# A change to a kernel

A Trainium2 kernel in raw Bass. Each change is traced through the code before it is run; then its result is given, and at the end why.

## The inputs

From the reference program:

~~~python
D_MODEL = 1024
BATCH = 1
SEQ = 512
DEPTH = 1
HEAD_DIM = 64
NSA_HEADS = 8
NSA_KV_GROUPS = 2
NSA_GROUP_SIZE = NSA_HEADS // NSA_KV_GROUPS
CMP_BLOCK = 32
CMP_STRIDE = 16
CMP_HIDDEN = 128
SEL_BLOCK = 64
SEL_TOP_N = 16
WINDOW = 512
Q_BLOCK = 128
FORCE_BONUS = 1.0e4
ROPE_THETA = 500000.0
ROPE_DIM = HEAD_DIM // 4
SGU_GROUPS = 4
SGU_CHUNK = 128
SGU_WIDTH = 512
SGU_GROUP_DIM = SGU_WIDTH // SGU_GROUPS
FFN_HIDDEN = -(-(8 * D_MODEL) // (3 * 256)) * 256
Q_WIDTH = NSA_HEADS * HEAD_DIM
KV_WIDTH = NSA_KV_GROUPS * HEAD_DIM
NSA_GATE_WIDTH = 3 * NSA_HEADS
MERGE_GATE_WIDTH = 2 * D_MODEL
IN_PROJ_WIDTH = Q_WIDTH + 6 * KV_WIDTH + NSA_GATE_WIDTH + 2 * SGU_WIDTH + MERGE_GATE_WIDTH
DEEPNORM_ALPHA = (2.0 * DEPTH) ** 0.25
DEEPNORM_BETA = (8.0 * DEPTH) ** -0.25
LN_EPS = 1e-5
NEG_INF = -1e30
kernel_name = "nsa_gmlp_hybrid_deepnorm"
~~~

The reference program's inputs, by name, type and shape:

~~~text
x: float32 [1, 512, 1024]
positions: int32 [1, 512]
w_in: float32 [1, 1024, 4376]
pe_ck: float32 [1, 32, 64]
w_ck1: float32 [1, 2048, 128]
w_ck2: float32 [1, 128, 64]
pe_cv: float32 [1, 32, 64]
w_cv1: float32 [1, 2048, 128]
w_cv2: float32 [1, 128, 64]
ln_sgu_g: float32 [1, 512]
ln_sgu_b: float32 [1, 512]
w_spatial: float32 [1, 4, 128, 128]
b_spatial: float32 [1, 4, 128]
w_branch_nsa: float32 [1, 512, 1024]
w_branch_sgu: float32 [1, 512, 1024]
w_out: float32 [1, 1024, 1024]
ln1_g: float32 [1, 1024]
ln1_b: float32 [1, 1024]
w_ffn_gate: float32 [1, 1024, 2816]
w_ffn_up: float32 [1, 1024, 2816]
w_ffn_down: float32 [1, 2816, 1024]
ln2_g: float32 [1, 1024]
ln2_b: float32 [1, 1024]
~~~

## The kernel

This version passes the check below. Parts that the changes do not touch are left out, as marked.

~~~python
def build_layer(nc, T):
    import math
    from contextlib import ExitStack
    import numpy as np
    import concourse.bass as bass
    from concourse import mybir
    fp32 = mybir.dt.float32
    f32r = mybir.dt.float32r
    i32 = mybir.dt.int32
    ALU = mybir.AluOpType
    ACT = mybir.ActivationFunctionType
    AX = mybir.AxisListType
    ds = bass.ds
    P = 128
    SEQ, D = T["x"].shape[1:]
    MT = SEQ // P
    KD = D // P
    DH = 64
    G, R = 2, 4
    PAIRS = R
    NCB = 31
    NB = 32
    STRIDE, BLOCK = 16, 32
    SG = 512
# ... lines 25 to 35 left out
    C_V = C_U + SG
    C_MERGE = C_V + SG
    U_Q, U_KVA, U_KVB, U_V, U_U = 0, 2, 4, 6, 8
    U_CK, U_MERGE0, U_CV, U_MERGE1 = 10, 11, 12, 13
    U_FILL0 = 14
    N_MERGE = 2 * D // 256
    U_BRANCH = U_FILL0 + N_MERGE - 2
# ... lines 43 to 54 left out
    w_in_d = T["w_in"][0].rearrange("(k p) n -> p k n", p=P)
# ... lines 56 to 71 left out
    with ExitStack() as ctx:
        def sb(name, shape, dt, scope=ctx):
            return scope.enter_context(nc.sbuf_tensor(name, shape, dt))
        def sem(name):
            return ctx.enter_context(nc.semaphore(name))
        stage0 = sb("stage0", [P, 2048], fp32)
# ... lines 78 to 81 left out
        stage = (stage0, stage1)
        wh = sb("wh", [P, 2, 2048], f32r)
        wl = sb("wl", [P, 2, 2048], f32r)
# ... lines 85 to 89 left out
        first = ExitStack()
# ... lines 91 to 106 left out
        obot = sb("obot", [P, PAIRS, P], fp32, first)
        otop = sb("otop", [P, PAIRS, P], fp32, first)
        wtl = sb("wtl", [P, 4, P], f32r, first)
        bsp = sb("bsp", [P, 4], fp32, first)
        cbias = sb("cbias", [P, MT, NB], fp32, first)
        any_block = sb("any_block", [P, MT], fp32, first)
        pos_i = sb("pos_i", [P, MT], i32, first)
        pos_f = sb("pos_f", [P, MT], fp32, first)
        freq = sb("freq", [P, HALF], fp32, first)
        ang = sb("ang", [P, 2, MT, HALF], fp32, first)
        trig = sb("trig", [P, 2, MT, HALF], fp32, first)
        gates = sb("gates", [P, MT, G, R, 3], fp32, first)
# ... lines 119 to 121 left out
        sb("behind_pe_in", [P, 2, P], fp32, first)
        pe_t = sb("pe_t", [P, 2, 16], fp32, first)
        w2 = sb("w2", [P, 3, DH], fp32, first)
        w2h = sb("w2h", [P, 3, DH], f32r, first)
        w2l = sb("w2l", [P, 3, DH], f32r, first)
        hidh = sb("hidh", [P, G * NB], f32r, first)
        hidl = sb("hidl", [P, G * NB], f32r, first)
        hvh = sb("hvh", [P, G, PAIRS, NB], f32r, first)
        hvl = sb("hvl", [P, G, PAIRS, NB], f32r, first)
        nmax = sb("nmax", [P, 2, G], fp32, first)
        rsum = sb("rsum", [P, 2, G], fp32, first)
        rinv = sb("rinv", [P, 2, G], fp32, first)
# ... lines 134 to 139 stand in the diff
        y = sb("y", [P, MT, D], fp32, second)
        lng = sb("lng", [P, 2, D], fp32, second)
        lnb = sb("lnb", [P, 2, D], fp32, second)
        stat = sb("stat", [P, MT, 2, 6], fp32, second)
        mv = sb("mv", [P, MT, 2], fp32, second)
# ... lines 145 to 240 left out
        w_arrived = [sem("w_arrived0"), sem("w_arrived1")]
        w_hi, w_lo, w_used = sem("w_hi"), sem("w_lo"), sem("w_used")
        quarter_hi, quarter_lo = sem("quarter_hi"), sem("quarter_lo")
        x_arrived = [sem(f"x_arrived{k}") for k in range(KD)]
        q_arrived = [sem(f"q_arrived{k}") for k in range(KD)]
# ... lines 246 to 286 left out
        ffn_half, silu_ok, fact_ok = sem("ffn_half"), sem("silu_ok"), sem("fact_ok")
        t_raw, t_hi, t_lo = sem("t_raw"), sem("t_hi"), sem("t_lo")
        mix_s1, mix_s2, mix_s3, mix_s4 = [sem(f"mix_s{k}") for k in range(1, 5)]
        quad_hi, quad_lo = sem("quad_hi"), sem("quad_lo")
        prod_done, prod_copy, prod_read, sum_ok = sem("prod_done"), sem("prod_copy"), sem("prod_read"), sem("sum_ok")
# ... lines 292 to 297 stand in the diff
        STEPS = [(qt, g, pr, br) for qt in TILE_ORDER for g in range(G) for pr in range(2) for br in range(3)]
        N_STEPS = len(STEPS)
        SOFT_STEPS = [a for a in range(N_STEPS) if STEPS[a][3] < 2]
        SOFT = {a: s for s, a in enumerate(SOFT_STEPS)}
        PT_BANKS = [0 if br == 2 else (qt + 2) // 2 for qt, g, pr, br in STEPS]
        PT_BEFORE = [sum(PT_BANKS[:a]) for a in range(N_STEPS + 1)]
        CMP_BANK = ps[:, O0 + 1, 2 * P:3 * P]
        CMP_AT = {(4 if a == 2 else a + 1): a for a in range(N_STEPS) if STEPS[a][2:] == (0, 2)}
        N_FILL = N_MERGE - 2
        PIECES = N_FILL * 2 * KD
        share = [FILL_SHARE[STEPS[i][0] if i < N_STEPS else -1] * FILL_BRANCH[i % 3] for i in range(N_STEPS + 3)]
# ... lines 309 to 320 stand in the diff
            def later(self, ins):
                ins.then_inc(self.s, 1)
                self.n = self.n + 1
            def __call__(self, ins):
                self.later(ins)
                self.eng.wait_ge(self.s, self.n)
        @block.sync
        def _(sp):
            def load(u, slot, parts, lo=None):
# ... lines 330 to 335 stand in the diff
                        for i in range(2)]
            def rows8(d, slot, col):
                s = w8(stage, slot)
                return [(s[:, 4 * i:4 * i + 4, :], d[:, 4 * i:4 * i + 4, ds(col, 256)]) for i in range(2)]
            for k in range(KD):
                sp.dma_start(x_sb[:, :, P * k:P * k + P], x_d[:, :, P * k:P * k + P]).then_inc(x_arrived[k], 16)
                sp.dma_start(w4(stage, k // 4)[:, k % 4, :], w_in_d[:, k, C_Q:C_Q + 512]).then_inc(q_arrived[k], 16)
# ... lines 343 to 349 left out
            for dst, src in smalls:
                sp.dma_start(dst, src, allow_slow_non_contiguous=True).then_inc(small_arrived, 16)
            for kh in range(2):
                load(U_KVA + kh, kh, rows4(w_in_d, kh, kh, C_KVA, 512))
            for kh in range(2):
                load(U_KVB + kh, kh, rows4(w_in_d, kh, kh, C_KVB, N_KVB))
            for u, col in ((U_V, C_V), (U_U, C_U)):
                for kh in range(2):
                    load(u + kh, kh, rows4(w_in_d, kh, kh, col, SG))
            def rows16(d, slot):
                s = w16(stage, slot)
                return [(s[:, 8 * i:8 * i + 8, :], d[:, 8 * i:8 * i + 8, :]) for i in range(2)]
            load(U_CK, 0, rows16(ck1_d, 0))
            load(U_MERGE0, 1, rows8(w_in_d, 1, C_MERGE))
            load(U_CV, 0, rows16(cv1_d, 0))
# ... lines 365 to 375 stand in the diff
            load(U_BRANCH + 3, 1, rows4(sgu_d, 1, 0, 512, 512))
            sp.wait_ge(o_end, PAIRS)
            sp.dma_start(y[:, :, :], x_d).then_inc(x2_arrived, 16)
            with sp.Fori(0, 2) as c:
                for kh in range(2):
                    load(2 * c + U_OUT + kh, kh, rows4(wout_d, kh, kh, 512 * c, 512))
            sp.wait_ge(mg_lo, KD)
            for i, (g_, b_) in enumerate((("ln1_g", "ln1_b"), ("ln2_g", "ln2_b"))):
                sp.dma_start(lng[:, i, :], as_rows(T[g_][0])).then_inc(ln_arrived, 16)
                sp.dma_start(lnb[:, i, :], as_rows(T[b_][0])).then_inc(ln_arrived, 16)
            with sp.Fori(0, FT // 2) as i:
                load(2 * i + U_FFN, 0, rows8(gate_d, 0, 256 * i))
                load(2 * i + U_FFN + 1, 1, rows8(up_d, 1, 256 * i))
            def down(j, slot):
                s = w2d(stage, slot)
                load(U_DOWN + j, slot, [(s[:, f:f + 1, :], down_d[:, ds(2 * j + f, 1), :]) for f in range(2)])
            with sp.Fori(0, N_DOWN // 2) as i:
# ... lines 393 to 396 left out
            for m in range(MT - 1):
                for h in h_ok:
                    sp.wait_ge(h, MT + m + 1)
                sp.dma_start(out_d[:, m, :], y[:, m, :]).then_inc(stored, 16)
            m = MT - 1
            for half in range(2):
                c = slice(512 * half, 512 * half + 512)
                sp.wait_ge(h_ok[half], MT + m + 1)
                sp.dma_start(out_d[:, m, c], y[:, m, c]).then_inc(stored, 16)
            sp.wait_ge(stored, 16 * (MT + 1))
        @block.gpsimd
        def _(pool):
# ... lines 409 to 438 left out
            pool.wait_ge(xt_done, KD)
# ... lines 440 to 471 left out
            pool.tensor_tensor(k[..., HALF:2 * HALF], t[2], t[3], ALU.add).then_inc(roped, 1)
            pool.wait_ge(pe_ok, 1)
            for c, tok in ((0, tok_k), (1, tok_v)):
                step(pool.memset(flat[:, c, :, :, NCB:NB], 0.0))
                pool.wait_ge(tok, 4)
                for g in range(G):
                    src = tok2[:, c, g, :].rearrange("p (n j) -> p j n", j=8)
                    for jh in range(2):
                        step(pool.tensor_tensor(
                            flat[:, c, 8 * jh:8 * jh + 8, g, 0:NCB], src[:, :, jh:jh + NCB],
                            pe_t[:, c, 8 * jh:8 * jh + 8].rearrange("p (j n) -> p j n", n=1).broadcast_to([P, 8, NCB]),
                            ALU.add))
                src = flat[:, c].rearrange("p j g n -> p (j g n)")
                step(pool.tensor_copy(flath[:, c, :], src))
                pool.tensor_tensor(flatl[:, c, :], src, flath[:, c, :].bitcast(fp32),
# ... lines 487 to 489 left out
            pool.wait_ge(w_lo, U_MERGE1 + 1)
            for br, v in ((0, kva[:, :, 3 * P:4 * P]), (1, kvb[:, :, P:2 * P])):
                for g in range(G):
                    src = v[:, :, DH * g:DH * g + DH]
                    hi = v_t[:, br, :, g, g, :]
                    step(pool.tensor_copy(hi, src))
                    pool.tensor_tensor(v_t[:, br, :, g, 1 - g, :], src, hi.bitcast(fp32),
                                       ALU.subtract).then_inc(vs_ok, 1)
            for i in range(N_STEPS + 3):
                if i - 1 in SOFT:
                    a = SOFT[i - 1]
                    n = P * (STEPS[i - 1][0] + 1)
# ... lines 502 to 513 stand in the diff
                    pool.wait_ge(quad_lo, 3 * n - 1)
                pool.tensor_tensor(quads(mix, 0), raw_quads(b, K0, 1), raw_quads(b, K1, 1),
                                   ALU.add).then_inc(mix_s1, 1)
            def mix_third(n, b):
                pool.wait_ge(mix_s4, n + 1)
                pool.tensor_tensor(quads(mix, 3), raw_quads(b, K0, 0), raw_quads(b, K0, 1),
                                   ALU.subtract).then_inc(mix_s3, 1)
            pool.wait_ge(second_neg, 1)
            pool.dma_start(second_l[:, :], stage[1][:, :], accum_op=ALU.add).then_inc(second_in, 16)
            pool.wait_ge(second_in, 16)
            pool.wait_ge(w_hi, U_FFN + 2)
            pool.wait_ge(w_lo, U_FFN + 1)
            pool.memset(scrap[:, :], 0.0).then_inc(w_lo, 1)
# ... lines 527 to 536 left out
        def _(act):
            def split(u, slot, n=2048):
                came, count = arrived(u)
                act.wait_ge(w_arrived[came], count)
                act.wait_ge(w_used, u - 1)
                act.copy(wh[:, slot, 0:n], stage[came][:, 0:n]).then_inc(w_hi, 1)
            def late_split(u, slot):
                act.wait_ge(w_arrived[slot], 16 * (u - slot) + LATE[slot])
                act.wait_ge(w_used, u - 1)
                act.copy(wh[:, slot, :], stage[slot][:, :]).then_inc(w_hi, 1)
            def hi(dst, src):
                return act.copy(dst, src)
            for k in range(KD):
                act.wait_ge(xt_done, k + 1)
                hi(xh[:, k, :], ps[:, 4 + k % 4, :]).then_inc(xt_hi, 1)
                act.wait_ge(q_arrived[k], 16)
                hi(w4(wh, k // 4)[:, k % 4, :], w4(stage, k // 4)[:, k % 4, :]).then_inc(
                    quarter_hi if k % 4 < 3 else w_hi, 1)
            def take_rows(c, dst, n, m):
                act.wait_ge(rows_done, 3 * c + m + 1)
                act.copy(dst[:, m, :], ps[:, m, 0:n]).then_inc(raw_act, 1)
# ... lines 558 to 569 left out
            act.copy(pe_t[:, :, :], ps[:, 7, 0:32].rearrange("p (c j) -> p c j", c=2)).then_inc(pe_ok, 1)
# ... lines 571 to 583 left out
            def operand_hi(t):
                act.wait_ge(tr_done, t + 1)
                bank = ps[:, 4 + t % 4, :]
                if t < 4:
                    for shifted in range(2):
                        for g in range(G):
                            of, to = rows_of(g), rows_of(g ^ shifted)
                            hi(k_t(ath, t - 2, g)[to, :], bank[of, :]).then_inc(op_hi, 1)
                else:
                    for h in range(2):
                        r = rows_of(h)
                        act.mul(q_t((t - 4) // 2)[r, 2 * (t % 2) + h, :], bank[r, :], -SCALE).then_inc(op_hi, 1)
# ... lines 596 to 602 left out
            hi(w2h[:, :, :], w2[:, :, :]).then_inc(w2_hi, 1)
# ... lines 604 to 606 left out
            act.wait_ge(w_arrived[1], arrived(U_MERGE0)[1])
            act.wait_ge(w_used, U_MERGE0 - 1)
            hi(wh[:, 1, 0:1024], stage[1][:, 0:1024]).then_inc(part_hi, 1)
            hi(wh[:, 1, 1024:2048], stage[1][:, 1024:2048]).then_inc(w_hi, 1)
# ... lines 611 to 613 left out
            def take_merge(f, u, second):
# ... lines 615 to 622 left out
                act.copy(merge[:, f, :], ps[:, M0 + f % 2, :]).then_inc(merge_out, 1)
# ... lines 624 to 626 left out
            def hidden_hi(c):
                act.wait_ge(hid_tr, c + 1)
                src = ps[:, 2 + c, 256:256 + G * NB]
                if c == 0:
                    hi(hidh[:, :], src).then_inc(hid_hi, 1)
                else:
                    hi(hvh[:, :, :, :], each_head(src)).then_inc(hid_hi, 1)
# ... lines 634 to 638 left out
            hi(wth[:, :, :].rearrange("p g t -> p (g t)"), ps[:, 5, :]).then_inc(wt_hi, 1)
# ... lines 640 to 650 left out
            hi(oth[:, :, :], v_raw).then_inc(vh_ok, 1)
            act.wait_ge(sct_done, 1)
            act.copy(sct[:, 0, :], ps[:, 0, :]).then_inc(sct_out[0], 1)
# ... lines 654 to 657 left out
            for j in range(PAIRS):
                for g in range(G):
                    r = slice(NB * j, NB * j + NB)
                    hi(vz[r, g, j % 2, g, :], ps[r, 3, DH * g:DH * g + DH]).then_inc(cmp_hi, 1)
# ... lines 662 to 666 left out
            def take_o(w):
                qt, g, pr, _ = STEPS[3 * w]
# ... lines 669 to 678 left out
            for i in range(N_STEPS + 3):
                if 2 <= i < N_STEPS + 2:
# ... lines 681 to 684 left out
                    for b in range(PT_BANKS[a]):
                        act.wait_ge(pt_done, PT_BEFORE[a] + b + 1)
                        w = min(512, n - 512 * b)
                        hi(pth[:, 512 * b:512 * b + w], ps[:, PT0 + b, 0:w]).then_inc(pt_hi, 1)
                if i in CMP_AT:
# ... lines 690 to 693 left out
                    last = [hi(dst, src) for dst, src in pair_parts(pch, CMP_BANK)][-1]
# ... lines 695 to 701 left out
                        p = prob[:, a % 2, hh, 0:n]
                        act.wait_ge(s_max, 2 * a + hh + 1)
                        act.activation(p, p, ACT.Exp, bias=nmax[:, a % 2, hh:hh + 1], scale=-1.0,
                                       accum_out=rsum[:, a % 2, hh:hh + 1]).then_inc(s_exp, 1)
                while f_out < fills_done(i + 1):
# ... lines 707 to 719 stand in the diff
            act.wait_ge(merge_out, 16)
            for f in (0, 8, 4, 12):
                if f == 8:
                    late_split(U_BRANCH + 1, 1)
                act.activation(merge[:, f:f + 4, :], merge[:, f:f + 4, :], ACT.Sigmoid).then_inc(sig_ok, 1)
            with act.Fori(0, 2) as c:
                late_split(2 * c + U_BRANCH + 2, 0)
                for f in range(4):
                    act.wait_ge(mg_ok, 4 * c + f + 1)
                    act.copy(xh[:, ds(4 * c + f, 1), :], merge[:, ds(4 * c + f, 1), :]).then_inc(mg_hi, 1)
                late_split(2 * c + U_BRANCH + 3, 1)
            def split_to(dst, u, slot, used):
                act.wait_ge(w_arrived[slot], arrived(u)[1])
                act.wait_ge(w_used, used)
                act.copy(dst, stage[slot][:, :]).then_inc(w_hi, 1)
            late_split(U_OUT + 2, 0)
            late_split(U_OUT + 3, 1)
            split_to(first_h[:, :], U_FFN, 0, U_BRANCH)
# ... lines 738 to 741 left out
            def ht_hi_of(m):
                act.wait_ge(ht_done, m + 1)
                hi(hth[:, :, P * m:P * m + P],
                   ps[:, 4 + 2 * (m % 2):6 + 2 * (m % 2), :].rearrange("p b (k t) -> p (b k) t", k=4)).then_inc(ht_hi, 1)
            root(0)
            act.wait_ge(w_arrived[1], arrived(U_FFN + 1)[1])
            act.mul(second_l[:, :], stage[1][:, :], -1.0).then_inc(second_neg, 1)
            hi(second_h[:, :], stage[1][:, :]).then_inc(w_hi, 1)
# ... lines 750 to 758 left out
            def t_hi_of(k, q):
                act.wait_ge(t_raw, k + 1)
                hi(t_quad(xh, q), t_raw_quad(q)).then_inc(t_hi, 1)
# ... lines 762 to 776 left out
            def mix_hi(n, pair):
# ... lines 778 to 780 left out
                hi(quads(wh, 2 + 2 * pair, 2), quads(mix, 2 * pair, 2)).then_inc(quad_hi, 1)
            def raw_hi(n, b):
                act.wait_ge(w_arrived[b], late_count(n + U_SEVEN, b))
                hi(quads(wh, 0, 2), raw_quads(b, K01, 0)).then_inc(quad_hi, 1)
            def last_hi(n, b):
                act.wait_ge(w_used, n + U_SEVEN)
                hi(quads(wh, 6), raw_quads(b, K1, 1)).then_inc(w_hi, 1)
            def prod_out(n):
                act.wait_ge(prod_done, 5 * n + 1)
                act.copy(part_sum[:, 0, :], ps[:, 0, 0:256]).then_inc(prod_copy, 1)
# ... lines 791 to 817 left out
            hi(spare_quad(wh), fact[:, 0, :]).then_inc(tile0_hi, 1)
# ... lines 819 to 824 left out
            def tiles_hi(j, slot):
                act.copy(ah[:, slot, :, :], fact[:, ds(2 * j, 2), :]).then_inc(a_hi, 1)
            n = N_SEVEN - 1
            act.wait_ge(w_arrived[0], late_count(U_DOWN, 0))
# ... lines 829 to 831 left out
            hi(wh[:, 0, 0:1024], stage[0][:, 0:1024]).then_inc(quad_hi, 1)
            act.wait_ge(prod_done, 5 * n + 3)
            hi(wh[:, 0, 1024:2048], stage[0][:, 1024:2048]).then_inc(w_hi, 1)
            hi(ah[:, 0, 1, :], fact[:, 1, :]).then_inc(a_hi, 1)
# ... lines 836 to 852 left out
        def _(dve):
            step = Steps(dve, dve_step)
            def split(u, slot, n=2048):
                dve.wait_ge(w_hi, u + 1)
                dve.tensor_tensor(wl[:, slot, 0:n], stage[slot][:, 0:n], wh[:, slot, 0:n].bitcast(fp32),
                                  ALU.subtract).then_inc(w_lo, 1)
            def fill_split(u):
                dve.wait_ge(w_hi, u + 1)
                dve.tensor_tensor(wl[:, u % 2, :], stage[0][:, :], wh[:, u % 2, :].bitcast(fp32),
                                  ALU.subtract).then_inc(w_lo, 1)
            def lo(dst, src, h):
                return dve.tensor_tensor(dst, src, h.bitcast(fp32), ALU.subtract)
            for k in range(KD):
                dve.wait_ge(xt_hi, k + 1)
                lo(xl[:, k, :], ps[:, 4 + k % 4, :], xh[:, k, :]).then_inc(xt_lo, 1)
                if k % 4 < 3:
                    dve.wait_ge(quarter_hi, 3 * (k // 4) + k % 4 + 1)
                else:
                    dve.wait_ge(w_hi, k // 4 + 1)
                lo(w4(wl, k // 4)[:, k % 4, :], w4(stage, k // 4)[:, k % 4, :], w4(wh, k // 4)[:, k % 4, :]).then_inc(
                    quarter_lo if k % 4 < 3 else w_lo, 1)
            def chunk(u, c, dst, n, n_next=2048, both=True):
                split(u + 2, 0, n_next)
                dve.wait_ge(rows_done, 3 * c + 2)
                dve.tensor_copy(dst[:, 1, :], ps[:, 1, 0:n]).then_inc(raw_dve, 1)
                dve.wait_ge(w_used, u + 2)
                dve.tensor_copy(dst[:, 3, :], ps[:, 3, 0:n]).then_inc(raw_dve, 1)
# ... lines 880 to 890 left out
            def operand_lo(t):
                bank = ps[:, 4 + t % 4, :]
                if t < 4:
                    dve.wait_ge(op_hi, 4 * (t - 1))
                    for shifted in range(2):
                        for g in range(G):
                            of, to = rows_of(g), rows_of(g ^ shifted)
                            lo(k_t(atl, t - 2, g)[to, :], bank[of, :], k_t(ath, t - 2, g)[of, :]).then_inc(op_lo, 1)
# ... lines 899 to 913 left out
            lo(w2l[:, :, :], w2[:, :, :], w2h[:, :, :]).then_inc(w2_lo, 1)
# ... lines 915 to 920 left out
            lo(wl[:, 1, 0:1024], stage[1][:, 0:1024], wh[:, 1, 0:1024]).then_inc(part_lo, 1)
            dve.wait_ge(w_hi, U_MERGE0 + 1)
            lo(wl[:, 1, 1024:2048], stage[1][:, 1024:2048], wh[:, 1, 1024:2048]).then_inc(w_lo, 1)
# ... lines 924 to 927 left out
            dve.tensor_scalar(vrs[:, 0, :], vmv[:, :, 1], EPS, None, ALU.add).then_inc(vsq_in, 1)
# ... lines 929 to 935 left out
            def normalise_v(tiles):
                for m in tiles:
                    step(dve.scalar_tensor_tensor(out=v_raw[:, m, :], in0=v_raw[:, m, :], scalar=vmv[:, m, 0:1],
                                                  in1=ln_g[:, :], op0=ALU.subtract, op1=ALU.mult))
                    dve.scalar_tensor_tensor(out=v_raw[:, m, :], in0=v_raw[:, m, :], scalar=vrs[:, 3, m:m + 1],
                                             in1=ln_b[:, :], op0=ALU.mult, op1=ALU.add).then_inc(vln_ok, 1)
            def hidden_lo(c):
                dve.wait_ge(hid_hi, c + 1)
                src = ps[:, 2 + c, 256:256 + G * NB]
                if c == 0:
                    lo(hidl[:, :], src, hidh[:, :]).then_inc(hid_lo, 1)
                else:
                    lo(hvl[:, :, :, :], each_head(src), hvh[:, :, :, :]).then_inc(hid_lo, 1)
# ... lines 949 to 963 left out
            lo(otl[:, :, :], v_raw, oth[:, :, :]).then_inc(vl_ok, 1)
# ... lines 965 to 968 left out
            for j in range(PAIRS):
                for g in range(G):
                    r = slice(NB * j, NB * j + NB)
                    dve.wait_ge(cmp_hi, G + G * (j + 1))
                    lo(vz[r, g, j % 2, 1 - g, :], ps[r, 3, DH * g:DH * g + DH], vz[r, g, j % 2, g, :]).then_inc(cmp_lo, 1)
# ... lines 974 to 979 left out
            rows = pc_flat.rearrange("p (r n) -> p r n", n=NB)
# ... lines 981 to 983 left out
            dve.tensor_tensor(rows, rows, per_row(cmax), ALU.subtract).then_inc(sc_max, 1)
# ... lines 985 to 991 left out
            def weigh_cmp(part):
# ... lines 993 to 1004 left out
                else:
                    dve.tensor_tensor(rows, rows, per_row(csum_f), ALU.mult).then_inc(pcmp_ok, 1)
# ... lines 1007 to 1017 left out
            def lo_prob(a):
                n = 2 * P * (STEPS[a][0] + 1)
                for b in range(PT_BANKS[a]):
                    dve.wait_ge(pt_hi, PT_BEFORE[a] + b + 1)
                    part = slice(512 * b, min(512 * b + 512, n))
                    lo(ptl[:, part], ps[:, PT0 + b, 0:part.stop - part.start], pth[:, part]).then_inc(pt_lo, 1)
            def lo_cmp(w):
                dve.wait_ge(ct_hi, w + 1)
                for (dst, src), (h, _) in zip(pair_parts(pcl, CMP_BANK), pair_parts(pch, CMP_BANK)):
                    last = lo(dst, src, h)
                last.then_inc(ct_lo, 1)
            def first_fill(part):
                u, cols = U_FILL0 + 1, slice(*((0, 512), (512, 1024), (1024, 2048))[part])
                dve.wait_ge(w_hi, u + 1)
# ... lines 1032 to 1046 stand in the diff
                if i in SOFT:
                    a = SOFT[i]
                    n = P * (STEPS[i][0] + 1)
                    if a >= 2:
                        dve.wait_ge(pt_done, PT_BEFORE[SOFT_STEPS[a - 2] + 1])
                    for hh in range(2):
                        dve.wait_ge(s_done, 2 * a + hh + 1)
                        dve.tensor_tensor_reduce(out=prob[:, a % 2, hh, 0:n], in0=ps[:, hh, 0:n], in1=mask[:, SEQ - n:SEQ],
                                                 scale=1.0, scalar=-NEG, op0=ALU.add, op1=ALU.min,
# ... lines 1056 to 1064 stand in the diff
                    lo_cmp(CMP_AT[i] // 6)
                if i >= 5 and i % 3 == 2:
                    w = (i - 5) // 3
                    qt, g, pr, _ = STEPS[3 * w]
                    r = slice(DH * g, DH * g + DH)
                    dve.wait_ge(o_hi, 2 * w + 2)
                    lo(otop[r, 2 * pr:2 * pr + 2, :], ps[r, O0 + w % 2, 0:2 * P].rearrange("p (k t) -> p k t", k=2),
                       oth[r, 2 * pr:2 * pr + 2, P * qt:P * qt + P]).then_inc(o_top, 1)
                    if qt == TILE_ORDER[-1]:
                        dve.wait_ge(o_top, w + 1)
                        dve.tensor_tensor(otl[r, 2 * pr:2 * pr + 2, P * qt:P * qt + P], otop[r, 2 * pr:2 * pr + 2, :],
# ... lines 1076 to 1083 stand in the diff
            split(U_BRANCH + 1, 1)
            with dve.Fori(0, 2) as c:
                dve.wait_ge(sig_ok, 2 * c + 2)
                for f in range(4):
                    if f < 3:
                        dve.wait_ge(br_done, 6 * c + f + 1)
                    else:
                        dve.wait_ge(w_used, 2 * c + U_BRANCH + 1)
                    gt = merge[:, ds(4 * c + f, 1), :]
                    dve.tensor_tensor(gt, gt, ps[:, f:f + 1, :], ALU.mult).then_inc(br_prod, 1)
                split(2 * c + U_BRANCH + 2, 0)
                for f in range(4):
                    if f < 3:
                        dve.wait_ge(br_done, 6 * c + 3 + f + 1)
                    else:
                        dve.wait_ge(w_used, 2 * c + U_BRANCH + 2)
# ... lines 1100 to 1102 left out
                    dve.tensor_tensor(gn, gn, gt, ALU.add).then_inc(mg_ok, 1)
# ... lines 1104 to 1106 left out
                split(2 * c + U_BRANCH + 3, 1)
            def split_to(dst, src_h, u, slot):
                dve.wait_ge(w_hi, u + 1)
                lo(dst, stage[slot][:, :], src_h).then_inc(w_lo, 1)
# ... lines 1111 to 1116 left out
            def variance(m, groups=None):
                groups = stat[:, m, :, :] if groups is None else groups
                step(dve.bn_aggr(mv[:, m, :], groups.rearrange("p a b -> p (a b)")))
                dve.tensor_scalar(nrm[:, m, 0:1], mv[:, m, 1:2], EPS, None, ALU.add).then_inc(var_ok, 1)
# ... lines 1121 to 1125 left out
            def norm(k):
# ... lines 1127 to 1137 left out
                at = step.n
                centre(1)
                dve.wait_ge(dve_step, at)
                step.later(dve.scalar_tensor_tensor(out=t, in0=r, scalar=v, in1=r, op0=ALU.mult, op1=ALU.mult))
                at = step.n
                centre(2)
                dve.wait_ge(dve_step, at)
                step.later(dve.tensor_scalar(t, t, -0.5, 1.5, ALU.mult, ALU.add))
                at = step.n
                centre(3)
                dve.wait_ge(dve_step, at)
                step(dve.tensor_tensor(t, t, r, ALU.mult))
                for half in range(2):
                    c = slice(512 * half, 512 * half + 512)
                    dve.scalar_tensor_tensor(out=y[:, m, c], in0=y[:, m, c], scalar=t, in1=lnb[:, ln, c],
                                             op0=ALU.mult, op1=ALU.add).then_inc(h_ok[half], 1)
            dve.wait_ge(x2_arrived, 16)
            split(U_OUT + 2, 0)
            for m in range(MT):
# ... lines 1157 to 1161 left out
                dve.wait_ge(mg_lo, KD + m + 1)
# ... lines 1163 to 1166 left out
            for m in range(MT):
# ... lines 1168 to 1172 left out
                dve.wait_ge(mg_lo, KD + MT + m + 1)
# ... lines 1174 to 1180 left out
            dve.wait_ge(w_lo, U_FFN + 2)
# ... lines 1182 to 1209 left out
            for k, q in enumerate((0, 2, 1, 3)):
                dve.wait_ge(t_hi, k + 1)
                lo(t_quad(xl, q), t_raw_quad(q), t_quad(xh, q)).then_inc(t_lo, 1)
# ... lines 1213 to 1218 left out
            def raw_lo(n, b):
                dve.wait_ge(quad_hi, 3 * n + 1)
                lo(quads(wl, 0, 2), raw_quads(b, K01, 0), quads(wh, 0, 2)).then_inc(quad_lo, 1)
            def mix_lo(n, pair):
                dve.wait_ge(quad_hi, 3 * n + 2 + pair)
                lo(quads(wl, 2 + 2 * pair, 2), quads(mix, 2 * pair, 2), quads(wh, 2 + 2 * pair, 2)).then_inc(quad_lo, 1)
            def last_lo(n, b):
                dve.wait_ge(w_hi, n + U_SEVEN + 1)
                lo(quads(wl, 6), raw_quads(b, K1, 1), quads(wh, 6)).then_inc(w_lo, 1)
# ... lines 1228 to 1232 left out
            first, shared = part_sum[:, 0:1, :], part_sum[:, 1:2, :]
            def sum_11(n, b):
# ... lines 1235 to 1238 left out
                dve.tensor_tensor(tile_half(n, b, 0, 0), first, prod(1), ALU.add).then_inc(prod_read, 1)
            def sums_shared(n, b, begin=False):
# ... lines 1241 to 1243 left out
                dve.tensor_tensor(shared, first, prod(5), ALU.add).then_inc(prod_read, 1)
                dve.wait_ge(prod_read, 4 * n + 2)
                dve.tensor_tensor(tile_half(n, b, 1, 1), shared, prod(4), ALU.add).then_inc(prod_read, 1)
            def sum_12(n, b):
                dve.wait_ge(prod_done, 5 * n + 4)
                dve.wait_ge(prod_read, 4 * n + 3)
                dve.tensor_tensor(tile_half(n, b, 0, 1), tile_half(n, b, 1, 1), prod(6), ALU.add).then_inc(sum_ok, 1)
            def sum_22(n, b):
# ... lines 1252 to 1255 left out
                dve.tensor_tensor(tile_half(n, b, 1, 0), shared, prod(7), ALU.add).then_inc(prod_read, 1)
            def sum_21(n, b):
# ... lines 1258 to 1260 left out
                dve.tensor_tensor(half, half, prod(2), ALU.add).then_inc(sum_ok, 1)
# ... lines 1262 to 1290 left out
            lo(spare_quad(wl), fact[:, 0, :], spare_quad(wh)).then_inc(tile0_lo, 1)
# ... lines 1292 to 1301 left out
            def first_down(part):
                if part:
                    dve.wait_ge(w_hi, U_DOWN + 1)
# ... lines 1305 to 1315 left out
            first_down(1).then_inc(w_lo, 1)
            dve.wait_ge(a_hi, 1)
            lo(al[:, 0, 1, :], fact[:, 1, :], ah[:, 0, 1, :]).then_inc(a_lo, 1)
# ... lines 1319 to 1340 left out
        def _(pe):
# ... lines 1342 to 1364 left out
            for k in range(KD):
# ... lines 1366 to 1370 left out
                else:
                    pe.wait_ge(w_lo, k // 4 + 1)
# ... lines 1373 to 1380 left out
            def tokens(u, lh, ll, n, before, after=None):
                for kh in range(2):
                    pe.wait_ge(w_lo, u + kh + 1)
# ... lines 1384 to 1405 left out
            pe.wait_ge(xt_lo, KD)
# ... lines 1407 to 1410 left out
            def operand(t):
                if t == 0:
                    pe.wait_ge(roped, 1)
                elif t == 3:
                    pe.wait_ge(pe_ok, 1)
                elif t == 4:
                    pe.wait_ge(tok_k, 4)
                elif t == 5:
                    pe.wait_ge(tok_v, 4)
                elif t >= 6:
                    pe.wait_ge(op_lo, 4 * (t - 5))
                for m in range(MT):
                    src = (kva[:, m, P * t:P * t + P] if t < 3 else
                           kvb[:, m, 0:P] if t == 3 else q_raw[:, m, P * (t - 4):P * (t - 4) + P])
                    last = transpose(ps[:, 4 + t % 4, P * m:P * m + P], src)
                last.then_inc(tr_done, 1)
            def operands(kh, m):
                for t in ((0, 1), (2,), (3,), (4,), (5,), (6,), (7,), ())[MT * kh + m]:
                    operand(t)
            tokens(U_U, xh, xl, SG, bank_free(4), operands)
            def merge_piece(u, piece, f):
# ... lines 1432 to 1437 stand in the diff
                    pe.wait_ge(merge_out, f - 1)
                col = slice(P * half, P * half + P)
                last = mm3(ps[:, M0 + half, :], w8(wh, u % 2)[:, k, col], w8(wl, u % 2)[:, k, col],
                           xh[:, k, :], xl[:, k, :], k == 0, k == KD - 1)
                if k == KD - 1:
                    last.then_inc(w_used if half else merge_half, 1)
            def compress(c, u):
                pe.wait_ge(w_lo, u + 1)
                pe.wait_ge(flat_ok, c + 1)
                for j in range(16):
                    cols = slice(G * NB * j, G * NB * (j + 1))
                    last = mm3(ps[0:G * NB, 4 + c, 0:P], flath[:, c, cols], flatl[:, c, cols],
                               w16(wh, u % 2)[:, j, :], w16(wl, u % 2)[:, j, :], j == 0, j == 15)
# ... lines 1451 to 1464 left out
            for piece in range(2 * KD):
# ... lines 1466 to 1506 left out
            piece = 0
# ... lines 1508 to 1513 left out
            for i in range(N_STEPS + 3):
# ... lines 1515 to 1544 left out
                if 2 <= i < N_STEPS + 2:
# ... lines 1546 to 1549 left out
                    if br < 2:
                        s = SOFT[a]
                        for b in range(PT_BANKS[a]):
                            for hh in range(2):
                                if b == 0:
                                    pe.wait_ge(p_ok[hh], s + 1)
                                for kt in range(2 * b, min(2 * b + 2, qt + 1)):
                                    at = 2 * P * (kt % 2) + P * hh
# ... lines 1558 to 1577 left out
            with pe.Fori(0, 2) as c:
                for b, (oh, ol) in enumerate(((oth, otl), (sgh, sgl))):
                    pe.wait_ge(w_lo, 2 * c + U_BRANCH + b + 1)
# ... lines 1581 to 1607 left out
            def last_rows(m, kh):
                tok = slice(P * m, P * m + P)
                if kh == 0:
                    pe.wait_ge(mg_lo, KD + m + 1)
# ... lines 1612 to 1618 left out
            pe.wait_ge(w_lo, U_OUT + 3)
            last_rows(0, 0)
            last_rows(1, 0)
            pe.wait_ge(w_lo, U_OUT + 4)
# ... lines 1623 to 1640 left out
            for half in range(2):
                tok = slice(SEQ // 2 * half, SEQ // 2 * half + SEQ // 2)
                for b, (gh, gl) in enumerate(views):
                    if half == 0:
                        pe.wait_ge(w_lo, U_FFN + b + 1)
                        pe.wait_ge(mg_lo, KD + MT + 2 * b + 2)
# ... lines 1647 to 1655 left out
            for b in range(2):
                pe.wait_ge(w_lo, U_FFN + 2 + b + 1)
                for f in range(2):
                    ffn_tile(b, f, w8(wh, b), w8(wl, b)).then_inc(w_used if f else ffn_half, 1)
# ... lines 1660 to 1664 left out
            def seven(n, begin=False):
# ... lines 1666 to 1682 left out
                pe.wait_ge(w_lo, n + U_SEVEN + 1)
# ... lines 1684 to 1698 left out
            def down_unit(j, slot):
                pe.wait_ge(w_lo, U_DOWN + 1 + j)
# ... lines 1701 to 1721 left out
            pe.wait_ge(w_lo, U_DOWN + 1)
# ... lines 1723 to 1734 left out
            for m in range(MT):
                order = ([(half, j) for half in range(2) for j in range(3)] if m else
                         [(half, j) for j in range(3) for half in range(2)])
                for half, j in order:
                    ring, dh, dl = late[j]
                    if m == 0 and half == 0:
                        pe.wait_ge(w_lo, U_DOWN + N_DOWN - 2 + j)
# ... lines 1742 to 1764 left out
~~~

## The check

Each version is built for the chip and then run in the instruction-level simulator with its race detector on. The run must end, and the outputs must be finite and agree with the reference within bounds. A version can fail by a data race, a semaphore race, a deadlock, NaN or inf, wrong values, a read of memory that it has not written, or a refusal by the build. The simulator fills memory that was never written with NaN and refuses most reads of bytes that still belong to an earlier tile.

## Change 1, to the kernel above

~~~diff
--- before.py
+++ after.py
@@ -134,6 +134,7 @@
         vstat = sb("vstat", [P, MT, 6], fp32, first)
         vmv = sb("vmv", [P, MT, 2], fp32, first)
         vrs = sb("vrs", [P, 4, MT], fp32, first)
+        landed = sb("landed", [P, 1], fp32, first)
         first.close()
         second = ExitStack()
         hid_sg = sb("hid_sg", [P, 2, SEQ], fp32, second)
@@ -292,6 +293,7 @@
         tile0_hi, tile0_lo, tile0_used = sem("tile0_hi"), sem("tile0_lo"), sem("tile0_used")
         a_hi, a_lo = sem("a_hi"), sem("a_lo")
         second_neg, second_in = sem("second_neg"), sem("second_in")
+        fill_neg, low_in = sem("fill_neg"), [sem("low_in0"), sem("low_in1")]
         rows_out = sem("rows_out")
         stored = sem("stored")
         block = ctx.enter_context(nc.Block())
@@ -309,12 +311,16 @@
         FILL_AT = [FILL_FIRST + round((PIECES - FILL_FIRST) * sum(share[:i]) / sum(share)) for i in range(N_STEPS + 4)]
         def fills_done(i):
             return FILL_AT[i] // KD
-        QUARTERS = [[] for _ in range(N_STEPS + 3)]
+        HALVES = [[] for _ in range(N_STEPS + 3)]
+        LANDED = [[] for _ in range(N_STEPS + 4)]
         for v in range(N_FILL - 1):
             end = next(i for i in range(N_STEPS + 3) if fills_done(i + 1) >= 2 * v + 2)
-            for quarter in range(4):
-                at = end - end % 3 + 2 + 3 * (quarter // 2)
-                QUARTERS[min(at, N_STEPS + 2)].append((U_FILL0 + v + 2, quarter))
+            at = end - end % 3 + 2
+            for half in range(2):
+                HALVES[min(at + 3 * half, N_STEPS + 2)].append((U_FILL0 + v + 2, half))
+            LANDED[min(at + 7, N_STEPS + 3)].append(U_FILL0 + v + 2)
+        def low_count(u):
+            return 16 * (u - U_FILL0 - 1)
         class Steps:
             def __init__(self, eng, s):
                 self.eng, self.s, self.n = eng, s, 0
@@ -330,6 +336,11 @@
                 sp.wait_ge(w_lo, u - 1 if lo is None else lo)
                 for dst, src in parts:
                     sp.dma_start(dst, src).then_inc(w_arrived[slot], 16)
+            def load_behind(u, parts):
+                for half in low_in:
+                    sp.wait_ge(half, low_count(u - 1))
+                for dst, src in parts:
+                    sp.dma_start(dst, src).then_inc(w_arrived[0], 16)
             def rows4(d, slot, kh, col, n):
                 s = w4(stage, slot, n)
                 return [(s[:, 2 * i:2 * i + 2, :], d[:, 4 * kh + 2 * i:4 * kh + 2 * i + 2, ds(col, n)])
@@ -365,11 +376,15 @@
             load(U_MERGE1, 1, rows8(w_in_d, 1, C_MERGE + 256))
             for v in range(N_FILL):
                 u = U_FILL0 + v
-                load(u, 0, rows8(w_in_d, 0, C_MERGE + 256 * (2 + v)), u if v else None)
+                rows = rows8(w_in_d, 0, C_MERGE + 256 * (2 + v))
+                if v > 2:
+                    load_behind(u, rows)
+                else:
+                    load(u, 0, rows, u if v else None)
             def nsa_rows(col):
                 s = w4(stage, 0)
                 return [(s[DH * g:DH * g + DH, :, :], nsa_d[g][:, :, ds(col, 512)]) for g in range(G)]
-            load(U_BRANCH, 0, nsa_rows(0), U_BRANCH)
+            load_behind(U_BRANCH, nsa_rows(0))
             sp.wait_ge(pv_done, N_STEPS)
             load(U_BRANCH + 1, 1, rows4(sgu_d, 1, 0, 0, 512))
             load(U_BRANCH + 2, 0, nsa_rows(512))
@@ -502,12 +517,20 @@
                     pool.wait_ge(rinv_ok, a + 1)
                     pool.tensor_scalar(prob[:, a % 2, 1, 0:n], prob[:, a % 2, 1, 0:n], rinv[:, a % 2, 1:2], None,
                                        ALU.mult).then_inc(p_ok[1], 1)
+                for u, half in HALVES[i - 1] if i else ():
+                    part = slice(1024 * half, 1024 * half + 1024)
+                    pool.wait_ge(fill_neg, 2 * (u - U_FILL0 - 2) + half + 1)
+                    pool.dma_start(wl[:, u % 2, part], stage[0][:, part], accum_op=ALU.add).then_inc(low_in[half], 16)
                 if i % 12 == 2 and 14 <= i < N_STEPS:
                     n = i // 12
                     qt = TILE_ORDER[n - 1]
                     pool.wait_ge(o_top, PAIRS * n)
                     pool.tensor_tensor(otl[:, :, P * qt:P * qt + P], otop[:, :, :], obot[:, :, :],
                                        ALU.add).then_inc(o_lo, 1)
+            for u, half in HALVES[N_STEPS + 2]:
+                part = slice(1024 * half, 1024 * half + 1024)
+                pool.wait_ge(fill_neg, 2 * (u - U_FILL0 - 2) + half + 1)
+                pool.dma_start(wl[:, u % 2, part], stage[0][:, part], accum_op=ALU.add).then_inc(low_in[half], 16)
             def mix_first(n, b, again=True):
                 pool.wait_ge(w_arrived[b], late_count(n + U_SEVEN, b))
                 if again:
@@ -707,13 +730,14 @@
                     u = U_FILL0 + f_out // 2
                     take_merge(4 + f_out, u, f_out % 2 == 1)
                     f_out += 1
-                for u, quarter in QUARTERS[i]:
-                    if quarter == 0:
+                for u, half in HALVES[i]:
+                    if half == 0:
                         act.wait_ge(w_arrived[0], arrived(u)[1])
                         act.wait_ge(w_used, u - 1)
-                    part = slice(512 * quarter, 512 * quarter + 512)
-                    last = act.copy(wh[:, u % 2, part], stage[0][:, part])
-                    last.then_inc(quarter_hi if quarter < 3 else w_hi, 1)
+                    part = slice(1024 * half, 1024 * half + 1024)
+                    act.mul(wl[:, u % 2, part], stage[0][:, part], -1.0).then_inc(fill_neg, 1)
+                    last = hi(wh[:, u % 2, part], stage[0][:, part])
+                    last.then_inc(w_hi if half else quarter_hi, 1)
             for k in range(4):
                 act.wait_ge(st_done, k + 1)
                 hi(sgh[:, k, :], ps[:, ST_BANKS[k], :]).then_inc(st_hi, 1)
@@ -1032,15 +1056,11 @@
                 last = lo(wl[:, u % 2, cols], stage[0][:, cols], wh[:, u % 2, cols])
                 if part == 2:
                     last.then_inc(w_lo, 1)
-            def lo_quarter(u, quarter):
-                if quarter < 3:
-                    dve.wait_ge(quarter_hi, 6 + 3 * (u - U_FILL0 - 2) + quarter + 1)
-                else:
-                    dve.wait_ge(w_hi, u + 1)
-                part = slice(512 * quarter, 512 * quarter + 512)
-                last = lo(wl[:, u % 2, part], stage[0][:, part], wh[:, u % 2, part])
-                if quarter == 3:
-                    last.then_inc(w_lo, 1)
+            def all_landed(u):
+                dve.wait_ge(w_hi, u + 1)
+                for half in low_in:
+                    dve.wait_ge(half, low_count(u))
+                dve.memset(landed[:, :], 0.0).then_inc(w_lo, 1)
             for i in range(N_STEPS + 3):
                 if i - 1 in SOFT:
                     norm_prob(i - 1)
@@ -1056,9 +1076,8 @@
                                                  accum_out=nmax[:, a % 2, hh:hh + 1]).then_inc(s_max, 1)
                 if 3 <= i < 6:
                     first_fill(i - 3)
-                if i >= 1:
-                    for u, quarter in QUARTERS[i - 1]:
-                        lo_quarter(u, quarter)
+                for u in LANDED[i]:
+                    all_landed(u)
                 if 2 <= i < N_STEPS + 2:
                     lo_prob(i - 2)
                 if i in CMP_AT:
@@ -1076,8 +1095,8 @@
                                           obot[r, 2 * pr:2 * pr + 2, :], ALU.add).then_inc(o_end, 1)
                 if i < 3:
                     weigh_cmp(i)
-            for u, quarter in QUARTERS[N_STEPS + 2]:
-                lo_quarter(u, quarter)
+            for u in LANDED[N_STEPS + 3]:
+                all_landed(u)
             for k in range(4):
                 dve.wait_ge(st_hi, k + 1)
                 lo(sgl[:, k, :], ps[:, ST_BANKS[k], :], sgh[:, k, :]).then_inc(st_lo, 1)
@@ -1432,6 +1451,10 @@
                 half, k = piece // KD, piece % KD
                 if piece == 0 and u == U_MERGE0:
                     pe.wait_ge(part_lo, 1)
+                elif u >= U_FILL0 + 2:
+                    if piece in (0, KD // 2):
+                        pe.wait_ge(low_in[piece // (KD // 2)], low_count(u))
+                        pe.wait_ge(*((quarter_hi, 6 + u - U_FILL0 - 1) if piece == 0 else (w_hi, u + 1)))
                 elif piece == (KD // 2 if u == U_MERGE0 else 0):
                     pe.wait_ge(w_lo, u + 1)
                 if k == 0 and f >= 2:
~~~

### Trace

1. Hunks in order.
 - `landed` [P,1] fp32 is added in `first`.
 - Semaphores `fill_neg` and `low_in[0..1]` are added.
 - `QUARTERS` becomes `HALVES`, with `LANDED` and `low_count`.
 - SP gets `load_behind`, which writes `stage[0]` after waits on `low_in`. It is used for v>2 and for U_BRANCH.
 - Pool issues accumulating DMAs from `stage[0]` halves into `wl[:, u % 2]`.
 - ACT writes the negative into `wl`, then the high part into `wh`.
 - DVE drops `lo_quarter` and gains `all_landed`.
 - PE waits on `low_in`, `quarter_hi` and `w_hi` instead of `w_lo` for u >= 16.

2. Constants. N_MERGE = 2*1024/256 = 8, so N_FILL = 6. Fill units are 14..19 and U_BRANCH = 14+8-2 = 20. `HALVES` covers v = 0..4, which is units 16..20. `low_count(16)` = 16, `low_count(17)` = 32, `low_count(20)` = 80. Each unit adds 16 to each `low_in`, so the counts fit. `load_behind` runs for u = 17, 18, 19 and 20, waiting for 16, 32, 48 and 64.

3. Is the arithmetic right? ACT stores -stage rounded to f32r in `wl`, and the DMA adds stage, giving stage - hi. The rounding of a negated value is taken as symmetric, and the kernel already does the same for `second_l`. The Trainium skill's DMA page places cast and accumulate on GpSimd only, and `pool.dma_start` is GpSimd. The operands are legal in SBUF.

4. Can two increments satisfy one `low_in` wait? Unit 17 half 0 needs `fill_neg` >= 3. ACT reaches that only after `w_arrived[0]` for unit 17, and that load waited for both `low_in` >= 16. So the DMAs on one semaphore are serial: unit 16's has landed before unit 17's starts. `low_in[0]` and `low_in[1]` are separate. The same chain holds for unit 20, because its load waits for 64 on both.

5. PE for unit 16. Piece 0 waits `low_in[0]` >= 16 and `quarter_hi` >= 6+16-14-1 = 7. The x quarters gave 6 and unit 16 half 0 gives the seventh. Piece 4 waits `low_in[1]` >= 16 and `w_hi` >= 17. In an 8x256 slot, elements 0..1023 are k = 0..3, so pieces 0..3 read half 0 and piece 4 starts half 1. For unit 19, `quarter_hi` >= 10 is the fourth of the new increments. Pieces 8..15 follow both waits in program order.

6. Do ACT's writes of `wl` and `wh` collide with older readers? For half 0, `act.wait_ge(w_used, u - 1)` makes unit u-2, the last user of the slot, finished. Half 1 comes later on ACT, behind the same wait. The Pool DMA is behind `fill_neg` >= 2(u-16)+half+1, so the negated values are complete before the read-modify-write.

7. Is there a cycle? `at` is 2 mod 3. ACT does half 0 at `at` and half 1 at `at+3`; Pool issues one trip later. On that Pool trip i-1 is 2 mod 3, a br 2 step outside `SOFT`, so no probability wait precedes the DMA. If the next unit's half 0 shares ACT trip `at+3`, half 1 of the earlier unit comes first in the list, Pool can issue it, and SP can then load. Items clamped to N_STEPS+2 are drained after the Pool loop. DVE's `all_landed` runs at `at+7`, after ACT trip `at+3`. No cycle appears in the printed lines.

8. `w_lo` and `landed`. DVE raises `w_lo` once per unit 16..20, in ascending order, after `first_fill` has given 16. `load(U_BRANCH + 1, ...)` needs 20, and U_BRANCH + 2 needs 21. The memset bytes are `first` memory. SP loads U_BRANCH + 2 behind `w_lo` >= 21 before it issues the `y` load, so the last memset is over by then. Growth is one small tensor at the end of `first`.

9. Who still reads `stage[0]` when `load_behind` overwrites it? The old `load` waited on `w_lo` >= u. That came from `lo_quarter(…, 3)`, itself behind `w_hi`, so both ACT's copy and DVE's read were closed. The new waits are only
 `for half in low_in: sp.wait_ge(half, low_count(u - 1))`.

 Unit 16 half 1 on ACT:
 `act.mul(wl[...], stage[0][:, part], -1.0).then_inc(fill_neg, 1)`, then
 `last = hi(wh[:, u % 2, part], stage[0][:, part])`, then `w_hi`.

 `fill_neg` reaches 2 when the mul ends, and the high copy is issued behind it. Pool waits only `fill_neg` >= 2 and starts the DMA; `low_in[1]` reaches 16. SP then writes unit 17 over `stage[0]`, elements 1024..2047 included. The chain mul -> `fill_neg` -> DMA -> `low_in` -> load never passes through the high copy.

10. Does another line close this? For half 0, the high copy precedes the half 1 mul on the in-order ACT queue, so `low_in[1]` covers it. For half 1 nothing follows. SP's previous wait, in `load(16)`, was `w_lo` >= 16, which concerns unit 15. Between units 17, 18, 19 and 20, SP has no wait at all other than `low_in`. Pool takes no wait on `w_hi` here, while the `second_l` path has `pool.wait_ge(w_hi, U_FFN + 2)`. `all_landed` waits `w_hi` on DVE, but SP does not look at its `w_lo` until U_BRANCH + 1. The omission stands.

11. Would time alone hide it? The copy of 1024 elements takes about 1 µs, from the ScalarE rate of 0.833 ns per element plus about 190 ns. The accumulating DMA has a fixed cost of about 2 µs. The bytes would therefore probably be read in time and the values stay right, but duration is not an order. A detector that follows semaphores finds ACT's read and SP's DMA write unordered.

12. Weighing. Counts, numerics, slots and progress all close. The one fault is `stage[0][:, 1024:2048]`, read by ACT's high copy of unit 16 and overwritten by the unit 17 load, repeated up to U_BRANCH. It exists on every schedule as a missing edge. The forecast is a reported data race; the remaining chance of a pass rests on a detector that judges by simulated time.

Verdict before the run: it fails with a data race (chance of passing: 25 in 100).

### Result

The version failed with a data race.

~~~text
RaceCondition: Single-core race (core 0)
WRITE(stage0) without proper synchronization with prior op READ(stage0) which is Activation instruction #129, but this WRITE is only synchronized with Activation instructions through #128. The current op is SDMA packets on HWDGE queue of SP (qSPDynamicHW) engines 0,1,2,3,4,5,6,7,8,9,10,11,12,13,14,15 (#57 on engine 0).
Prior Instruction I-849 : ACT TensorCopy out=[dt.float32r@wh_set+1024:[[4096, 128], [1, 1024]]] in=[dt.float32@stage0_set+1024:[[2048, 128], [1, 1024]]]  update:S[w_hi]++1
Current Instruction I-126 :  SP DMACopy out=[dt.float32@stage0_set+1024:[[2048, 128], [256, 4], [1, 256]]] in=[dt.float32@in_w_in_set+2244120:[[4376, 128], [560128, 4], [1, 256]]] queue=qSPDynamicHW mode=Copy oob_is_err=True cce_op=AluOpType.bypass single_packet=False ant_dge_precooked=True  update:S[w_arrived0]+=16
~~~

## Trying a fix

Steps 9 and 10 found this fault. I-849 is unit 16's half 1 high copy from `stage0`+1024, Activation #129; I-126 is SP's load over it, with order proven only through #128, the negation. `load_behind` must also wait for `w_hi` to reach `u`, at all four calls.

~~~diff
--- before.py
+++ after.py
@@ -338,4 +338,5 @@
                     sp.dma_start(dst, src).then_inc(w_arrived[slot], 16)
             def load_behind(u, parts):
+                sp.wait_ge(w_hi, u)
                 for half in low_in:
                     sp.wait_ge(half, low_count(u - 1))
~~~

`w_hi` reaches `u` at the half 1 high copy of unit u-1, so 17 to 20 order all four overwrites; `low_in` still orders the accumulating reads. That copy needs only the already issued load and `w_used`, so no new cycle appears. What remains is a fault that the first hid: DVE rewrites `landed` with no wait between memsets. A pass is likely. Chance of passing: 82 in 100.

The patched version passed the check.

The run confirms that waiting for `w_hi` at `u` cures the fault; it was not run on a chip. The patch gives up only the overlap of that copy with the next load. "That copy needs only the already issued load and `w_used`" is false: on ACT it also stands behind earlier waits, such as `s_max`, as the negation already did. "No wait between memsets" is false too: `all_landed` waits for `w_hi` and `low_in`.

## Why change 1 failed

The rule is the checker's: a DMA's write must be synchronised with every prior read of its bytes by a compute instruction, and order with one ACT instruction covers only those up to it in the queue. Before the change, `w_lo` at `u` stood behind both ACT's copy and DVE's read. On a chip the order is equally missing, but the copy of roughly 1 µs starts beside a DMA with about 2 µs of fixed cost. Harm is therefore unclear (not run).

The trace in hindsight. The forecast was right. Step 5's "The x quarters gave 6" is false: the six increments of `quarter_hi` come from copies of quarters of the first weight slots into `wh`, while the x copies raise `xt_hi`; the count of 6 holds. Step 9 decided it, and step 10 tested the other lines that might close the gap. Recounted against the code: `low_count(16)` = 16, `low_count(20)` = 80, `quarter_hi` 7 for unit 16 and 10 for unit 19, `w_lo` 20 and 21 for the branch loads. The result settles step 12's doubt whether the detector judges by simulated time: it reported the missing order. It also supports step 10's reading that half 0 is covered, since synchronisation reached #128. The patched version passed with the counts and slots of steps 4 to 8 unchanged and one wait added on SP. Step 11's view that values would stay right remains not run.

To carry over. When a buffer's reload is moved behind a new semaphore chain, list every reader of the old contents and check that the end of each one is ordered before the reload by some link of the chain. The accumulating DMA is covered by its own `low_in`; a copy issued just after the instruction that raises `fill_neg`, on the same engine, is not covered by that increment. A reader that no link covers needs an order of its own, such as a wait before the reload or, for a read by a compute instruction, a place ahead of a compute instruction on the same engine whose increment the chain waits for.
